# A change to a kernel

A Trainium2 kernel in Tile for eight cores. Each change is traced through the code before it is run; then its result is given, and at the end why.

## The inputs

From the reference program:

~~~python
D_MODEL = 1024
BATCH = 1
SEQ = 2048
DEPTH = 1
CHUNK = 64
SSD_HEADS = 16
SSD_HEAD_DIM = 64
SSD_INNER = SSD_HEADS * SSD_HEAD_DIM
SSD_GROUPS = 2
SSD_STATE = 128
SSD_CONV = 4
SSD_SCAN_CHUNK = CHUNK
CONV_DIM = SSD_INNER + 2 * SSD_GROUPS * SSD_STATE
SB_HEADS = 16
SB_HEAD_DIM = 64
SB_INNER = SB_HEADS * SB_HEAD_DIM
SB_BLOCK = 128
N_BRANCH = 2
IN_SIZES = (SSD_INNER, CONV_DIM, SSD_HEADS, SB_INNER, SB_INNER, SB_INNER, SB_INNER, N_BRANCH * D_MODEL)
IN_COLS = sum(IN_SIZES)
EPS = 1e-6
kernel_name = "hybrid_ssd_stickbreaking_gated_block"
_drawn_inputs = setup_float32
def setup_float32(seed: int = 0) -> dict:
    key = jax.random.key(0)
    ks = jax.random.split(key, 16)
    f32 = jnp.float32
    x = jax.random.normal(ks[0], (BATCH, SEQ, D_MODEL), f32)
    norm_pre = 1.0 + 0.05 * jax.random.normal(ks[1], (DEPTH, D_MODEL), f32)
    w_in = jax.random.normal(ks[2], (DEPTH, D_MODEL, IN_COLS), f32) * D_MODEL ** -0.5
    b_gate = 0.02 * jax.random.normal(ks[3], (DEPTH, N_BRANCH * D_MODEL), f32)
    conv_w = jax.random.normal(ks[4], (DEPTH, SSD_CONV, CONV_DIM), f32) * SSD_CONV ** -0.5
    conv_b = 0.02 * jax.random.normal(ks[5], (DEPTH, CONV_DIM), f32)
    u = jax.random.uniform(ks[6], (DEPTH, SSD_HEADS), f32)
    dt0 = jnp.exp(u * (math.log(0.1) - math.log(0.001)) + math.log(0.001))
    dt_bias = dt0 + jnp.log(-jnp.expm1(-dt0))
    a_log = jnp.log(jax.random.uniform(ks[7], (DEPTH, SSD_HEADS), f32, 1.0, 16.0))
    d_skip = 1.0 + 0.05 * jax.random.normal(ks[8], (DEPTH, SSD_HEADS), f32)
    ssd_norm = 1.0 + 0.05 * jax.random.normal(ks[9], (DEPTH, SSD_INNER), f32)
    w_ssd_proj = jax.random.normal(ks[10], (DEPTH, SSD_INNER, D_MODEL), f32) * SSD_INNER ** -0.5
    w_sb_proj = jax.random.normal(ks[11], (DEPTH, SB_INNER, D_MODEL), f32) * SB_INNER ** -0.5
    w_out = jax.random.normal(ks[12], (DEPTH, D_MODEL, D_MODEL), f32) * D_MODEL ** -0.5
    norm_post = 1.0 + 0.05 * jax.random.normal(ks[13], (DEPTH, D_MODEL), f32)
    return {"x": x, "norm_pre": norm_pre, "w_in": w_in, "b_gate": b_gate,
            "conv_w": conv_w, "conv_b": conv_b, "dt_bias": dt_bias, "a_log": a_log,
            "d_skip": d_skip, "ssd_norm": ssd_norm, "w_ssd_proj": w_ssd_proj,
            "w_sb_proj": w_sb_proj, "w_out": w_out, "norm_post": norm_post}
def setup_float32(seed=0):
    import zlib
    import numpy as np
    out = dict(_drawn_inputs(seed))
    spreads = {}
    factors = {'b_gate': 8.0, 'conv_b': 2.862, 'd_skip': 3.058}
    for name, (base, spread) in spreads.items():
        noise = np.random.default_rng([zlib.crc32(name.encode()), seed]).standard_normal(out[name].shape)
        drawn = base * np.exp(spread * noise) if base else spread * noise
        out[name] = __import__('jax').numpy.asarray(drawn.astype(out[name].dtype))
    for name, factor in factors.items():
        out[name] = (out[name] * factor).astype(out[name].dtype)
    return out
def setup_inputs():
    return {k: jnp.asarray(v).astype(jnp.bfloat16) for k, v in setup_float32(0).items()}
~~~

## The kernel

This version passes the check below. Parts that the changes do not touch are left out, as marked.

~~~python
import concourse.bass as bass
from concourse import mybir
from contextlib import ExitStack
F32 = mybir.dt.float32
BF = mybir.dt.bfloat16
FP16 = mybir.dt.float16
AF = mybir.ActivationFunctionType
OP = mybir.AluOpType
# ... lines 9 to 14 stand in the diff
class K:
    def __init__(self, tc, ins, outs, es):
        self.tc, self.nc, self.ins = tc, tc.nc, ins
        self.x = ins["x"][0]
        self.w_in = ins["w_in"][0].rearrange("(k p) n -> p k n", p=128)
        self.out = outs[0][0]
        self.const = es.enter_context(tc.sbuf_pool(name="const", bufs=1))
        self.wp = es.enter_context(tc.sbuf_pool(name="wp", bufs=1))
        self.act = es.enter_context(tc.sbuf_pool(name="act", bufs=1))
        self.work = es.enter_context(tc.sbuf_pool(name="work", bufs=1))
        self.ps_z = es.enter_context(tc.psum_pool(name="psz", bufs=4))
        self.ps_av = es.enter_context(tc.psum_pool(name="psav", bufs=2))
        self.ps_m = es.enter_context(tc.psum_pool(name="psm", bufs=2))
    def misc(self, name="m", dt=F32, n=512):
        return self.ps_m.tile([128, n], dt, name=name, tag="m")
    def run(self):
        nc = self.nc
# ... lines 32 to 81 stand in the diff
    def loads(self):
        nc, ins = self.nc, self.ins
        const, wp = self.const, self.wp
        pid = nc.sync.partition_id()
        self.pid = pid
        self.xo = [self.work.tile([128, 1024], BF, name=f"xo{i}", tag=f"hn{i}") for i in range(2)]
        self.xh = self.work.tile([6, 1024], BF, name="xh", tag="seg1")
        for hf in range(2):
            nc.sync.dma_start(out=self.xo[hf][:], in_=self.x[bass.ds(pid * 128 + hf * 1024, 128), :])
        for hf in range(2):
            off = (pid * 128 + 2045) % 2048 if hf == 0 else pid * 128 + 1021
            nc.sync.dma_start(out=self.xh[hf * 3:hf * 3 + 3, :], in_=self.x[bass.ds(off, 3), :])
        npre = const.tile([128, 8], BF, name="npre")
        nc.scalar.dma_start(out=npre[:], in_=ins["norm_pre"][0].rearrange("(k p) -> p k", p=128))
        self.npre = npre
        cwBC = const.tile([128, 4, 4], BF, name="cwBC")
        cbBC = const.tile([128, 4], BF, name="cbBC")
# ... lines 99 to 102 left out
        ones_f = const.tile([128, 128], F32, name="ones_f")
        nc.gpsimd.memset(ones_f[:], 1.0)
        self.ones_f = ones_f
        flags = const.tile([6, 8], F32, name="flags")
        nc.gpsimd.affine_select(out=flags[:], in_=ones_f[0:6, 0:8], pattern=[[4, 8]], compare_op=OP.is_gt,
                                fill=0.0, base=-2, channel_multiplier=1)
        self.hmask = const.tile([6, 1], F32, name="hmask")
        nc.sync.dma_start(out=self.hmask[:], in_=flags[:, bass.ds(pid, 1)])
        dtb = const.tile([128, 2], BF, name="dtb")
        alog = const.tile([128, 2], BF, name="alog")
        dsk = const.tile([128, 2], BF, name="dsk")
        for t, nm in ((alog, "a_log"), (dtb, "dt_bias"), (dsk, "d_skip")):
            nc.sync.dma_start(out=t[:], in_=ins[nm][:, bass.ds(pid * 2, 2)].to_broadcast([128, 2]))
        self.dtb, self.dsk, self.alog = dtb, dsk, alog
        wBC = wp.tile([128, 8, 512], BF, name="wBC", tag="wBC")
# ... lines 118 to 121 left out
        ones = const.tile([128, 128], BF, name="ones")
        nc.vector.tensor_copy(ones[:], ones_f[:])
        self.ones = ones
        def sel(name, dt, op, mult, step):
            t = const.tile([128, 128], dt, name=name)
            nc.gpsimd.affine_select(out=t[:], in_=ones_f[:], pattern=[[step, 128]], compare_op=op,
                                    fill=0.0, base=0, channel_multiplier=mult)
            return t
        self.ident = sel("ident", BF, OP.is_equal, 1, -1)
        epst = const.tile([128, 1], F32, name="epst")
        nc.vector.memset(epst[:], EPS)
        self.epst = epst
# ... lines 134 to 136 left out
        self.tri_ld = sel("tri_ld", BF, OP.is_ge, -1, 1)
# ... lines 138 to 151 left out
    def slab(self, name, off, t=None):
        if t is None:
            t = self.wp.tile([128, 8, 128], BF, name=name)
        self.nc.sync.dma_start(out=t[:, :, 0:128], in_=self.w_in[:, :, bass.ds(self.pid * 128 + off, 128)])
        return t
    def loads2(self):
        nc, ins, const, wp, pid = self.nc, self.ins, self.const, self.wp, self.pid
        wv = wp.tile([128, 8, 130], BF, name="wv")
        nc.vector.tensor_copy(wv[0:1, 0, 0:1], self.hown[0:1, 0, 0, 0:1])
        self.wv = self.slab("wv", 4624, wv)
        nc.sync.dma_start(out=wv[:, :, 128:130], in_=self.w_in[:, :, bass.ds(pid * 2 + 2560, 2)])
        self.wxs = self.slab("wxs", 1024)
        self.wz = self.slab("wz", 0)
        self.wzb = self.slab("wzb", 5648)
        cw = const.tile([128, 4], BF, name="cw")
        cbrow = const.tile([128, 128], BF, name="cbrow")
        nc.vector.memset(cbrow[:], 0.0)
        nc.sync.dma_start(out=cw[:], in_=ins["conv_w"][0].rearrange("t c -> c t")[bass.ds(pid * 128, 128), :])
        nc.sync.dma_start(out=cbrow[0:1, :], in_=ins["conv_b"][:, bass.ds(pid * 128, 128)])
        self.cbrow = cbrow
        cwf = self.cwf
        diag = const.tile([128, 4, 128], BF, name="diag")
        self.diag = diag
        nc.vector.tensor_copy(cwf[:, 0, :], cw[:])
        for t in range(4):
            nc.gpsimd.tensor_tensor(diag[:, t, :], self.ident[:], cwf[:, 0, t:t + 1].to_broadcast([128, 128]), OP.mult)
    def loads3(self):
        nc, ins, const, wp = self.nc, self.ins, self.const, self.wp
        wg = wp.tile([128, 4, 8, 512], BF, name="wg", tag="big")
        self.wg = wg
        nc.vector.tensor_copy(wg[0:1, 0, 0, 0:1], self.hown[0:1, 1, 0, 0:1])
        for i in range(4):
            nc.sync.dma_start(out=wg[:, i], in_=self.w_in[:, :, 6672 + i * 512: 6672 + (i + 1) * 512])
        bg = const.tile([128, 16], BF, name="bg")
        nc.sync.dma_start(out=bg[:], in_=ins["b_gate"][0].rearrange("(m p) -> p m", p=128))
        snorm = const.tile([128, 8], BF, name="snorm")
# ... lines 188 to 194 stand in the diff
        nc, work, act = self.nc, self.work, self.act
        nc.scalar.preload_act_table_set(T_EXP)
        hown = act.tile([128, 2, 8, 128], BF, name="hown", tag="hown")
        self.hown = hown
        self.hT = []
# ... lines 200 to 202 left out
        for hf in range(2):
            junk = work.tile([128, 1024], BF, name="junk", tag="junk")
            nc.scalar.activation(junk[:], self.xo[hf][:], AF.Square, accum_out=ss[:, hf:hf + 1])
            nc.scalar.activation(rs[:, hf:hf + 1], ss[:, hf:hf + 1], AF.Ln, bias=self.epst[:], scale=1.0 / 1024)
            nc.scalar.activation(rs[:, hf:hf + 1], rs[:, hf:hf + 1], AF.Exp, scale=-0.5)
            hn = self.xo[hf]
            nc.vector.tensor_scalar(hn[:], hn[:], rs[:, hf:hf + 1], None, OP.mult)
            pt = self.misc("pt", BF, 1024)
            for k in range(8):
                nc.tensor.transpose(pt[:, k * 128:(k + 1) * 128], hn[:, k * 128:(k + 1) * 128], self.ident[:])
            nc.vector.tensor_tensor(hown[:, hf], pt[:].rearrange("p (k r) -> p k r", k=8),
                                    self.npre[:].unsqueeze(2).to_broadcast([128, 8, 128]), OP.mult)
            ht = self.wp.tile([128, 8, 8, 128], BF, name=f"hT{hf}", tag=f"hT{hf}")
            self.hT.append(ht)
            self.allgather(ht[:].rearrange("p r k l -> p r (k l)"), hown[:, hf].rearrange("p k l -> p (k l)"), ht[:])
            if hf == 0:
# ... lines 219 to 222 left out
        junk = work.tile([128, 1024], BF, name="junk", tag="junk")
        nc.scalar.activation(junk[0:6, :], xh[:], AF.Square, accum_out=ss[0:6, 2:3])
        nc.scalar.activation(rs[0:6, 2:3], ss[0:6, 2:3], AF.Ln, bias=self.epst[0:6], scale=1.0 / 1024)
        nc.scalar.activation(rs[0:6, 2:3], rs[0:6, 2:3], AF.Exp, scale=-0.5)
        nc.scalar.activation(self.aneg[:], self.alog[:], AF.Exp)
        nc.vector.tensor_scalar(self.aneg[:], self.aneg[:], -1.0, None, OP.mult)
        hh = xh
        nc.vector.tensor_scalar(hh[:], xh[:], rs[0:6, 2:3], self.hmask[:], OP.mult, OP.mult)
        pt = self.misc("pth", BF, 1024)
        for k in range(8):
            nc.tensor.transpose(pt[:, k * 6:(k + 1) * 6], hh[:, k * 128:(k + 1) * 128], self.ident[0:6, 0:6])
        hal = act.tile([128, 8, 6], BF, name="hal")
        nc.vector.tensor_tensor(hal[:], pt[:, 0:48].rearrange("p (k r) -> p k r", k=8),
                                self.npre[:].unsqueeze(2).to_broadcast([128, 8, 6]), OP.mult)
        bcxa = work.tile([128, 4, 2, 131], BF, name="bcxa", tag="seg0")
        bcx = []
        for b in range(4):
            p = self.misc("pbc")
            for k in range(8):
                nc.tensor.matmul(p[:, 0:256].rearrange("p (h l) -> p h l", h=2), self.wBC[:, k, b * 128:(b + 1) * 128],
                                 hown[:, :, k, :], start=(k == 0), stop=(k == 7))
# ... lines 244 to 248 left out
            bcx.append(t)
        nc.scalar.preload_act_table_set(T_SILU)
        src = self.wp.tile([128, 8, 2, 256], BF, name="bcsrc", tag="wBC")
        for b in range(4):
            p = self.misc("pbcc")
# ... lines 254 to 257 left out
            nc.scalar.activation(src[:, 4 * g, w, :], p[:, 0:256], AF.Silu, bias=self.cbBC[:, b:b + 1])
            nc.gpsimd.tensor_copy(src[:, 4 * g + 1:4 * g + 4, w, :], src[:, 4 * g:4 * g + 1, w, :].to_broadcast([128, 3, 256]))
        self.BCT = act.tile([128, 8, 2, 256], BF, name="BCT")
        self.alltoall(self.BCT[:].rearrange("p r a b -> p r (a b)"), src[:].rearrange("p r a b -> p r (a b)"), self.BCT[:])
    def allgather(self, dst, src, whole):
        with self.tc.collective(replica_groups=GROUPS, shared_outs=[whole], sems=1) as cc:
            inc = cc.remote_dma_broadcast_einops(dst, src, remote_sem=cc.sems[0], repeat="R p f -> S p R f")
            cc.wait_inc(cc.sems[0], inc, acquire=[whole])
    def alltoall(self, dst, src, whole):
# ... lines 267 to 278 stand in the diff
                for k in range(8):
                    nc.tensor.matmul(pg[:, mm * 256:(mm + 1) * 256].rearrange("p (h l) -> p h l", h=2),
                                     self.wg[:, m // 4, k, (m % 4) * 128:(m % 4 + 1) * 128], self.hown[:, :, k, :],
# ... lines 282 to 288 stand in the diff
        self.w_ssd, self.w_sb = wpr[:, 0], wpr[:, 1]
# ... lines 290 to 298 stand in the diff
    def proj(self, w, c, name):
        nc = self.nc
        p = self.misc(name)
        for k in range(8):
# ... lines 303 to 309 stand in the diff
        def pk():
            p = self.proj(self.wk, c, "pk")
            t = act.tile([128, 512], BF, name=f"k{c}")
            nc.vector.tensor_copy(t[:], p[:])
            s["k"] = t
        def pq():
            p = self.proj(self.wq, c, "pq")
            for h in range(2):
                hs = slice(h * 64, (h + 1) * 64)
                nc.vector.tensor_copy(self.qp[c % 2][h][hs, :], p[hs, :])
        def pv(b2):
            if b2 == 0:
                s["v"] = act.tile([128, 4, 2, 65], BF, name=f"v{c}")
                nc.gpsimd.memset(s["v"][:, :, :, 64:65], -1.0)
                s["dtr"] = work.tile([128, 4, 2], F32, name="dtr", bufs=2)
            pv = self.misc("pv")
            for bb in range(2):
                r = (c % 2) * 4 + b2 * 2 + bb
                for k in range(8):
                    nc.tensor.matmul(pv[:, bb * 130:(bb + 1) * 130], self.hT[hf][:, r, k, :], self.wv[:, k, :],
                                     start=(k == 0), stop=(k == 7))
            pvv = pv[:, 0:260].rearrange("p (b n) -> p b n", b=2)
# ... lines 332 to 337 stand in the diff
            if c == 0:
                nc.gpsimd.memset(t[:, 0:3], 0.0)
            else:
                nc.gpsimd.tensor_copy(t[:, 0:3], self.st[c - 1]["xbc"][:, 512:515])
            nc.vector.tensor_copy(t[:, 3:515], p[:])
            s["xbc"] = t
        def conv():
            t = s["xbc"]
            p = self.misc("pxc")
            for b in range(4):
                sl = p[:, b * 128:(b + 1) * 128]
                for tt in range(4):
# ... lines 350 to 372 stand in the diff
                              start=start, stop=stop)
    def sp_stage(self, c):
        nc, work = self.nc, self.work
        s = self.st[c]
        dt = work.tile([128, 4, 2], F32, name="dt", bufs=2)
        nc.scalar.activation(dt[:], s["dtr"][:], AF.Softplus)
        s["dt"] = dt
        s["sp"] = {}
        for j in range(4 * c + 4):
            q0 = max(0, j - 4 * c)
            w = 512 - 128 * q0
            for h in range(2):
                z = self.ps_z.tile([128, 512], F32, name="z", tag="z")
                self.z_mm(z, c, j, h, w, q0, True, True)
                sp = work.tile([128, w], FP16, name=f"sp{w}", bufs=26 if w == 512 else 2)
                nc.scalar.activation(sp[:], z[:, :w], AF.Softplus, scale=0.125)
                if j >= 4 * c:
# ... lines 390 to 400 stand in the diff
        nc, work = self.nc, self.work
        s = self.st[c]
        q0 = max(0, j - 4 * c)
        w = 512 - 128 * q0
        for h in range(2):
# ... lines 406 to 408 left out
            wt = work.tile([128, 512], BF, name="wt", bufs=4)
            nc.scalar.activation(wt[:, :w], z[:, :w], AF.Exp, scale=0.125)
            if j >= 4 * c:
                nc.gpsimd.affine_select(out=wt[:, 0:128], in_=wt[:, 0:128], pattern=[[1, 128]],
                                        compare_op=OP.is_gt, fill=0.0, base=0, channel_multiplier=-1)
# ... lines 414 to 419 stand in the diff
        n = 4 - q0
        for h in range(2):
            wt, acc = s["wt"].pop((j, h)), s["acc"][h]
            av = self.ps_av.tile([128, 4, 65], F32, name="av")
            for qb in range(q0, 4):
                nc.tensor.matmul(av[:, qb, :], wt[:, (qb - q0) * 128:(qb - q0 + 1) * 128],
                                 self.st[cj]["v"][:, jj, h, :], start=True, stop=True)
            if j == 0:
                nc.vector.tensor_copy(acc[:], av[:, :, 0:64])
            else:
                E = work.tile([128, 4], F32, name="E", bufs=4)
                nc.vector.tensor_scalar(E[:, q0:4], av[:, q0:4, 64], 1.0, None, OP.add)
                nc.gpsimd.tensor_tensor(acc[:, q0:4, :], acc[:, q0:4, :], E[:, q0:4].unsqueeze(2).to_broadcast([128, n, 64]), OP.mult)
                nc.vector.tensor_tensor(acc[:, q0:4, :], acc[:, q0:4, :], av[:, q0:4, 0:64], OP.add)
    def o_finish(self, c):
        nc, s = self.nc, self.st[c]
        obf = self.work.tile([128, 4, 128], BF, name="obf", bufs=1)
        for h in range(2):
            nc.vector.tensor_copy(obf[:, :, h * 64:(h + 1) * 64], s["acc"][h][:])
# ... lines 439 to 449 stand in the diff
        ahl = work.tile([128, 2, 4, 2], BF, name="ahl")
        nc.vector.tensor_copy(ahl[:, 0], adt[:])
        nc.vector.tensor_tensor(ahl[:, 1], adt[:], ahl[:, 0], OP.subtract)
        pa = self.misc("pa")
        for i in range(2):
            nc.tensor.matmul(pa[:, 0:8], self.tri_ld[:], ahl[:, i].rearrange("p a b -> p (a b)"), start=(i == 0), stop=(i == 1))
        for i in range(2):
            nc.tensor.matmul(pa[:, 8:16], self.ones[:], ahl[:, i].rearrange("p a b -> p (a b)"), start=(i == 0), stop=(i == 1))
        acs = work.tile([128, 2, 8], F32, name="acs")
# ... lines 459 to 481 stand in the diff
            nc.tensor.transpose(pb[:, b * 128:(b + 1) * 128], self.BCT[:, R, 0, hf * 128:(hf + 1) * 128], self.ident[:])
# ... lines 483 to 501 stand in the diff
        nc.scalar.activation(wst[:], wst[:], AF.Exp)
        dcy = work.tile([128, 4, 2, 128], BF, name="dcy", tag="dcy")
        for h in range(2):
            nc.scalar.activation(dcy[:, :, h, :], s["seg"][h][:], AF.Exp)
        eac = work.tile([128, 512], BF, name="eac")
        nc.scalar.activation(eac[:], s["bcs"][:], AF.Exp)
        nc.vector.tensor_tensor(wst[:], wst[:], dt[:].rearrange("p a b -> p (a b)"), OP.mult)
        nc.gpsimd.affine_select(out=dcy[:], in_=dcy[:], pattern=[[0, 8], [1, 128]], compare_op=OP.is_ge,
# ... lines 510 to 523 stand in the diff
        S_list = []
        for b in range(4):
            S_list.append(self.S_bf)
            if c == 3 and b == 3:
                break
            Sn = work.tile([128, 128], F32, name="Sn", bufs=2)
            Sb = work.tile([128, 128], BF, name="Sb", bufs=6)
            if self.S_prev is None:
                nc.vector.tensor_copy(Sn[:], pst[:, 0:128])
            else:
                for h in range(2):
                    nc.vector.scalar_tensor_tensor(Sn[:, h * 64:(h + 1) * 64], self.S_prev[:, h * 64:(h + 1) * 64],
                                                   dec[:, b * 2 + h:b * 2 + h + 1],
# ... lines 537 to 550 stand in the diff
            for h in range(2):
# ... lines 552 to 637 stand in the diff
        with tc.manual_schedule(engines={mybir.EngineType.Activation}):
            k.run()
~~~

## The check

Each version is built for the chip and then run in the instruction-level simulator with its race detector on. The run must end, and the outputs must be finite and agree with the reference within bounds. A version can fail by a data race, a semaphore race, a deadlock, NaN or inf, wrong values, a read of memory that it has not written, or a refusal by the build. The simulator fills memory that was never written with NaN and refuses most reads of bytes that still belong to an earlier tile. Tile gives a tile its slot at its first write; tiles of one tag take their slots in the order in which the code first writes them, while other ready work may be reordered; a deadlock over slots is found when the kernel is built.

## Change 1, to the kernel above

~~~diff
--- before.py
+++ after.py
@@ -9,6 +9,7 @@
 GROUPS = [list(range(8))]
 EPS = 1e-6
 T_SILU = "silu_and_others"
+T_TANH = "exp_and_others"
 T_EXP = "natural_log_exp_and_others"
 def input_shard_spec():
     return {}
@@ -32,50 +33,70 @@
         self.loads()
         self.prologue()
         self.st = [dict() for _ in range(4)]
-        self.g_h = [self.act.tile([128, 8, 128], BF, name=f"g{i}", tag=f"g{i}") for i in range(2)]
-        self.o_h = [self.act.tile([128, 8, 128], BF, name=f"o{i}", tag=f"o{i}") for i in range(2)]
         self.S_prev = self.S_bf = None
         self.ax, self.tl = {}, {}
-        self.fill = []
-        for f in self.proj_pieces(0):
+        self.gA = self.act.tile([128, 8, 128], BF, name="gA")
+        self.oA = self.act.tile([128, 8, 128], BF, name="oA")
+        kqv = [self.kqv_pieces(c) for c in range(4)]
+        xz = [self.xz_pieces(c) for c in range(4)]
+        gate = self.gate_pieces()
+        for f in kqv[0]:
             f()
         for c in range(4):
-            self.silu_stage(c)
+            n = 4 * c + 4
+            if c == 1:
+                ht, pid = self.hT[1], self.pid
+                for i in range(2):
+                    nc.sync.dma_start(out=self.hown[:, 1, :, i * 64:(i + 1) * 64],
+                                      in_=ht[:, bass.ds(pid // 2 + 4 * i, 1), :, bass.ds((pid % 2) * 64, 64)].rearrange("p a k l -> p (a k) l"))
             if c == 2:
                 self.load_wout()
+            fill = self.weave(xz[c], self.ssd_pre_steps(c))
+            if c == 1:
+                fill = self.weave(fill, gate[0:2])
+            if c == 2:
+                fill = self.weave(gate[6:8], fill)
+            self.set_fill(fill, n)
+            self.sp_stage(c)
+            self.pump(99)
+            if c == 2:
+                self.load_wtail()
+            fill = self.ssd_post_steps(c)
             if c < 3:
-                self.fill += self.proj_pieces(c + 1)
-            if c < 2:
-                g = self.gate_pieces(c)
-                self.fill = [f for p in zip(self.fill, g) for f in p] + self.fill[len(g):] + g[len(self.fill):]
-            n = 4 * c + 4
-            slots = 2 * n
-            self.rate = len(self.fill) / (1.5 * n + 1.0)
-            self.credit = 0.0
-            self.sp_stage(c)
+                fill = self.weave(fill, kqv[c + 1])
+            if c == 1:
+                fill = self.weave(fill, gate[2:6])
+            if c == 3:
+                t0 = self.tail_pieces(0)
+                fill = [f for p in zip(fill[:4], t0[:3] + [lambda: None]) for f in p] + fill[4:]
+                fill += t0[3:] + self.tail_pieces(1) + self.tail_pieces(2)[:2]
+            self.set_fill(fill, n)
+            self.nc.scalar.preload_act_table_set(T_TANH)
+            self.exp_begin(c)
             self.exp_a(c, 0)
+            self.silus(c)
             for j in range(n):
+                if c == 3 and j == 1:
+                    self.gate_tanh(99)
+                    self.nc.scalar.preload_act_table_set(T_EXP)
                 if j + 1 < n:
                     self.exp_a(c, j + 1)
-                if j == 1:
-                    self.ssd_post(c)
-                    if c % 2 == 1:
-                        self.exchange(c // 2, "S")
-                    if c == 3:
-                        self.fill = self.tail_pieces(0) + self.tail_pieces(1)[:3]
-                        self.rate = len(self.fill) / (n - 3.0)
-                self.pump()
+                self.pump(1)
                 self.exp_b(c, j)
             self.pump(99)
             self.o_finish(c)
-            if c % 2 == 1:
-                self.exchange(c // 2, "O")
-            if c == 1:
-                self.load_wtail()
-        for f in self.tail_pieces(1)[3:]:
+            if c > 0:
+                self.exchange(c - 1, "O")
+        for f in self.tail_pieces(2)[2:]:
             f()
-    def pump(self, n=None):
-        self.credit += self.rate if n is None else n
+    @staticmethod
+    def weave(a, b):
+        items = [((i + 0.5) / len(a), 0, f) for i, f in enumerate(a)] + [((i + 0.5) / len(b), 1, f) for i, f in enumerate(b)]
+        return [f for _, _, f in sorted(items, key=lambda t: t[:2])]
+    def set_fill(self, fill, slots):
+        self.fill, self.credit, self.rate = list(fill), 0.999, len(fill) / slots
+    def pump(self, n):
+        self.credit += self.rate * n
         while self.credit >= 1 and self.fill:
             self.credit -= 1
             self.fill.pop(0)()
@@ -188,7 +209,9 @@
         nc.sync.dma_start(out=snorm[:], in_=ins["ssd_norm"][0].rearrange("(k p) -> p k", p=128))
         npost = const.tile([128, 1024], BF, name="npost")
         nc.sync.dma_start(out=npost[:], in_=ins["norm_post"][:, :].to_broadcast([128, 1024]))
-        self.snorm, self.npost = snorm, npost
+        self.npost = npost
+        self.snf = const.tile([128, 8], F32, name="snf")
+        nc.vector.tensor_copy(self.snf[:], snorm[:])
         self.bgf = const.tile([128, 16], F32, name="bgf")
         nc.vector.tensor_copy(self.bgf[:], bg[:])
     def prologue(self):
@@ -267,12 +290,13 @@
         with self.tc.collective(replica_groups=GROUPS, shared_outs=[whole], sems=1) as cc:
             inc = cc.remote_dma_broadcast_einops(dst, src, remote_sem=cc.sems[0], rearrange="R P S F -> S P R F")
             cc.wait_inc(cc.sems[0], inc, acquire=[whole])
-    def gate_pieces(self, part):
+    def gate_pieces(self):
         nc = self.nc
-        if part == 0:
-            self.th = self.act.tile([128, 16, 256], BF, name="th", tag="th")
-        th = self.th
+        self.gt = []
         def piece(m2):
+            if m2 == 0:
+                self.th = self.act.tile([128, 16, 256], BF, name="th", tag="th")
+            th = self.th
             pg = self.misc("pg")
             for mm in range(2):
                 m = m2 * 2 + mm
@@ -282,7 +306,8 @@
                                      start=(k == 0), stop=(k == 7))
             nc.vector.tensor_tensor(th[:, m2 * 2:m2 * 2 + 2, :], pg[:].rearrange("p (a b) -> p a b", a=2),
                                     self.bgf[:, m2 * 2:m2 * 2 + 2].unsqueeze(2).to_broadcast([128, 2, 256]), OP.add)
-        return [lambda m2=m2: piece(m2) for m2 in range(part * 4, part * 4 + 4)]
+            self.gt.append(m2)
+        return [lambda m2=m2: piece(m2) for m2 in range(8)]
     def load_wtail(self):
         nc = self.nc
         wpr = self.wp.tile([128, 2, 8, 1024], BF, name="wpr", tag="big")
@@ -290,9 +315,12 @@
         nc.sync.dma_start(out=self.w_ssd, in_=self.ins["w_ssd_proj"][0].rearrange("(k p) n -> p k n", p=128))
         nc.sync.dma_start(out=self.w_sb, in_=self.ins["w_sb_proj"][0].rearrange("(k p) n -> p k n", p=128))
         for k in range(8):
-            nc.gpsimd.tensor_tensor(self.w_ssd[:, k, :], self.w_ssd[:, k, :], self.snorm[:, k:k + 1].to_broadcast([128, 1024]), OP.mult)
-    def gate_tanh(self):
-        self.nc.scalar.activation(self.th[:], self.th[:], AF.Tanh, scale=0.5)
+            nc.vector.tensor_scalar(self.w_ssd[:, k, :], self.w_ssd[:, k, :], self.snf[:, k:k + 1], None, OP.mult)
+    def gate_tanh(self, n):
+        for _ in range(min(n, len(self.gt))):
+            m2 = self.gt.pop(0)
+            t = self.th[:, m2 * 2:m2 * 2 + 2, :]
+            self.nc.scalar.activation(t, t, AF.Tanh, scale=0.5)
     def load_wout(self):
         self.w_out = self.wp.tile([128, 8, 1024], BF, name="w_out", tag="hT0")
         self.nc.sync.dma_start(out=self.w_out[:], in_=self.ins["w_out"][0].rearrange("(k p) n -> p k n", p=128))
@@ -303,7 +331,7 @@
             nc.tensor.matmul(p[:].rearrange("p (r l) -> p r l", r=4), w[:, k, :],
                              self.hT[c // 2][:, (c % 2) * 4:(c % 2) * 4 + 4, k, :], start=(k == 0), stop=(k == 7))
         return p
-    def proj_pieces(self, c):
+    def kqv_pieces(self, c):
         nc, act, work = self.nc, self.act, self.work
         s = self.st[c]
         hf = c // 2
@@ -332,6 +360,10 @@
             nc.vector.tensor_copy(s["v"][:, b2 * 2:b2 * 2 + 2, :, 0:64], pvv[:, :, 0:128].rearrange("p b (h d) -> p b h d", h=2))
             nc.vector.tensor_tensor(s["dtr"][:, b2 * 2:b2 * 2 + 2, :], pvv[:, :, 128:130],
                                     self.dtb[:].unsqueeze(1).to_broadcast([128, 2, 2]), OP.add)
+        return [pk, pq, lambda: pv(0), lambda: pv(1)]
+    def xz_pieces(self, c):
+        nc, act, work = self.nc, self.act, self.work
+        s = self.st[c]
         def pxs():
             p = self.proj(self.wxs, c, "pxs")
             t = act.tile([128, 515], BF, name="xbc", bufs=2)
@@ -350,23 +382,21 @@
                     nc.tensor.matmul(sl, t[:, b * 128 + tt:b * 128 + tt + 128], self.diag[:, tt, :], start=(tt == 0), stop=False)
                 nc.tensor.matmul(sl, self.row0[:], self.cbrow[:], start=False, stop=True)
             xs = work.tile([128, 4, 2, 64], BF, name="xs", bufs=2)
-            nc.vector.tensor_copy(xs[:].rearrange("p a b c -> p (a b c)"), p[:])
+            nc.vector.tensor_scalar(xs[:].rearrange("p a b c -> p (a b c)"), p[:], 0.5, None, OP.mult)
             s["xs"] = xs
         def pz(nm, w):
             p = self.proj(w, c, "p" + nm)
             t = work.tile([128, 512], BF, name=nm, bufs=2)
-            nc.vector.tensor_copy(t[:], p[:])
+            nc.vector.tensor_scalar(t[:], p[:], 0.5, None, OP.mult)
             s[nm] = t
-        return [pk, pq, lambda: pv(0), lambda: pv(1), pxs, lambda: pz("zs", self.wz), conv, lambda: pz("zb", self.wzb)]
-    def silu_stage(self, c):
+        return [pxs, lambda: pz("zs", self.wz), conv, lambda: pz("zb", self.wzb)]
+    def silus(self, c):
         nc, s = self.nc, self.st[c]
-        nc.scalar.preload_act_table_set(T_SILU)
         xs = s["xs"][:].rearrange("p a b c -> p (a b c)")
-        nc.scalar.activation(xs, xs, AF.Silu)
-        nc.scalar.activation(s["zs"][:], s["zs"][:], AF.Silu)
-        nc.scalar.activation(s["zb"][:], s["zb"][:], AF.Silu)
-        if c == 2:
-            self.gate_tanh()
+        for x in (xs, s["zs"][:], s["zb"][:]):
+            th = self.work.tile([128, 512], BF, name="sth", bufs=1)
+            nc.scalar.activation(th[:], x, AF.Tanh)
+            nc.vector.scalar_tensor_tensor(x, th[:], 1.0, x, OP.add, OP.mult)
     def z_mm(self, z, c, j, h, w, q0, start, stop):
         cj, jj = j // 4, j % 4
         self.nc.tensor.matmul(z[:, :w], self.st[cj]["k"][:, jj * 128:(jj + 1) * 128], self.qp[c % 2][h][:, q0 * 128:512],
@@ -390,11 +420,9 @@
                     nc.gpsimd.affine_select(out=sp[:, 0:128], in_=sp[:, 0:128], pattern=[[1, 128]],
                                             compare_op=OP.is_gt, fill=0.0, base=0, channel_multiplier=-1)
                 s["sp"][j, h] = sp
-            if j == 1:
-                self.ssd_pre(c)
-            self.credit += self.rate / 2
-            self.pump(0)
-        nc.scalar.preload_act_table_set(T_EXP)
+            self.pump(1)
+    def exp_begin(self, c):
+        work, s = self.work, self.st[c]
         s["acc"] = [work.tile([128, 4, 64], F32, name=f"acc{h}", bufs=1) for h in range(2)]
         s["wt"] = {}
     def exp_a(self, c, j):
@@ -414,6 +442,7 @@
             s["wt"][j, h] = wt
     def exp_b(self, c, j):
         nc, work = self.nc, self.work
+        self.gate_tanh(1)
         s = self.st[c]
         q0 = max(0, j - 4 * c)
         cj, jj = j // 4, j % 4
@@ -439,11 +468,18 @@
         pt = self.misc("pto", BF, 1024)
         for qb in range(4):
             nc.tensor.transpose(pt[:, qb * 128:(qb + 1) * 128], obf[:, qb, :], self.ident[:])
-        nc.vector.tensor_tensor(self.o_h[c // 2][:, (c % 2) * 4:(c % 2) * 4 + 4, :].rearrange("p a b -> p (a b)"),
-                                pt[:, 0:512], s["zb"][:], OP.mult)
-    def ssd_pre(self, c):
+        nc.vector.tensor_tensor(self.half_dst("O", c), pt[:, 0:512], s["zb"][:], OP.mult)
+    def half_dst(self, kind, c):
+        if c < 2:
+            t = self.gA if kind == "S" else self.oA
+            return t[:, c * 4:c * 4 + 4, :].rearrange("p a b -> p (a b)")
+        t = self.act.tile([128, 8, 64], BF, name=f"src{kind}{c}", tag=f"src{kind}")
+        self.st[c]["src" + kind] = t
+        return t[:].rearrange("p a b -> p (a b)")
+    def ssd_pre_steps(self, c):
+        return [lambda: self.pre0(c), lambda: self.pre1(c, 0), lambda: self.pre1(c, 1), lambda: self.pre2(c)]
+    def pre0(self, c):
         nc, work, s = self.nc, self.work, self.st[c]
-        hf = c // 2
         dt = s["dt"]
         adt = work.tile([128, 4, 2], F32, name="adt")
         nc.vector.tensor_tensor(adt[:], dt[:], self.aneg[:].unsqueeze(1).to_broadcast([128, 4, 2]), OP.mult)
@@ -459,23 +495,26 @@
         nc.vector.tensor_copy(acs[:].rearrange("p a b -> p (a b)"), pa[:, 0:16])
         wst = work.tile([128, 8], F32, name="wst")
         nc.vector.tensor_tensor(wst[:], acs[:, 1], acs[:, 0], OP.subtract)
-        s["acs"], s["wst"] = acs, wst
+        s["acs"], s["wst"], s["ahl"] = acs, wst, ahl
         s["seg"] = []
-        s["bc"] = []
-        bcs = work.tile([128, 512], F32, name="bcs", tag="yo")
-        for h in range(2):
-            p = self.misc("pbcast")
-            for b in range(4):
-                for i in range(2):
-                    nc.tensor.matmul(p[:, b * 128:(b + 1) * 128], ahl[:, i, b, h:h + 1].to_broadcast([128, 128]),
-                                     self.tri_ld[:], start=(i == 0), stop=(i == 1))
-            nc.vector.tensor_copy(bcs[h * 64:(h + 1) * 64, :], p[h * 64:(h + 1) * 64, :])
-            seg = work.tile([128, 4, 128], F32, name=f"seg{h}", tag=f"seg{h}")
-            for b in range(4):
-                nc.vector.tensor_scalar(seg[:, b, :], p[:, b * 128:(b + 1) * 128],
-                                        acs[:, 0, b * 2 + h:b * 2 + h + 1], 0.0, OP.subtract, OP.min)
-            s["seg"].append(seg)
-        s["bcs"] = bcs
+        s["bcs"] = work.tile([128, 512], F32, name="bcs", tag="yo")
+    def pre1(self, c, h):
+        nc, work, s = self.nc, self.work, self.st[c]
+        acs, ahl, bcs = s["acs"], s["ahl"], s["bcs"]
+        p = self.misc("pbcast")
+        for b in range(4):
+            for i in range(2):
+                nc.tensor.matmul(p[:, b * 128:(b + 1) * 128], ahl[:, i, b, h:h + 1].to_broadcast([128, 128]),
+                                 self.tri_ld[:], start=(i == 0), stop=(i == 1))
+        nc.vector.tensor_copy(bcs[h * 64:(h + 1) * 64, :], p[h * 64:(h + 1) * 64, :])
+        seg = work.tile([128, 4, 128], F32, name=f"seg{h}", tag=f"seg{h}")
+        for b in range(4):
+            nc.vector.tensor_scalar(seg[:, b, :], p[:, b * 128:(b + 1) * 128],
+                                    acs[:, 0, b * 2 + h:b * 2 + h + 1], 0.0, OP.subtract, OP.min)
+        s["seg"].append(seg)
+    def pre2(self, c):
+        nc, work, s = self.nc, self.work, self.st[c]
+        hf = c // 2
         pb = self.misc("pbt", BF, 1024)
         for b in range(4):
             R = (c % 2) * 4 + b
@@ -483,19 +522,13 @@
         Bn = work.tile([128, 4, 128], BF, name="Bn")
         nc.vector.tensor_copy(Bn[:].rearrange("p a b -> p (a b)"), pb[:, 0:512])
         s["Bn"] = Bn
-        xs = s["xs"]
-        xdt = work.tile([128, 4, 2, 128], BF, name="xdt", tag="xdt")
-        nc.gpsimd.memset(xdt[:, :, 0, 64:128], 0.0)
-        nc.gpsimd.memset(xdt[:, :, 1, 0:64], 0.0)
-        for h in range(2):
-            nc.gpsimd.tensor_tensor(xdt[:, :, h, h * 64:(h + 1) * 64], xs[:, :, h, :],
-                                    dt[:, :, h:h + 1].to_broadcast([128, 4, 64]), OP.mult)
-        xd = work.tile([128, 4, 2, 64], BF, name="xd")
-        nc.gpsimd.tensor_tensor(xd[:], xs[:], self.dsk[:].unsqueeze(1).unsqueeze(3).to_broadcast([128, 4, 2, 64]), OP.mult)
-        s["xdt"], s["xd"] = xdt, xd
-    def ssd_post(self, c):
+    def ssd_post_steps(self, c):
+        return [lambda: self.post0(c), lambda: self.post1(c), lambda: self.post2(c), lambda: self.post3(c), lambda: self.post4(c)]
+    def bt(self, c, b, w):
+        hf = c // 2
+        return self.BCT[:, (c % 2) * 4 + b, w, hf * 128:(hf + 1) * 128]
+    def post0(self, c):
         nc, work, s = self.nc, self.work, self.st[c]
-        hf = c // 2
         acs, wst, dt, xs = s["acs"], s["wst"], s["dt"], s["xs"]
         dec = work.tile([128, 8], F32, name="dec")
         nc.scalar.activation(dec[:], acs[:, 1], AF.Exp)
@@ -510,14 +543,28 @@
                                 fill=0.0, base=0, channel_multiplier=-1)
         xw = work.tile([128, 4, 2, 64], BF, name="xw")
         nc.gpsimd.tensor_tensor(xw[:], xs[:], wst[:].rearrange("p (a b) -> p a b", a=4).unsqueeze(3).to_broadcast([128, 4, 2, 64]), OP.mult)
-        def bt(b, w):
-            return self.BCT[:, (c % 2) * 4 + b, w, hf * 128:(hf + 1) * 128]
+        xdt = work.tile([128, 4, 2, 128], BF, name="xdt", tag="xdt")
+        nc.gpsimd.memset(xdt[:, :, 0, 64:128], 0.0)
+        nc.gpsimd.memset(xdt[:, :, 1, 0:64], 0.0)
+        for h in range(2):
+            nc.gpsimd.tensor_tensor(xdt[:, :, h, h * 64:(h + 1) * 64], xs[:, :, h, :],
+                                    dt[:, :, h:h + 1].to_broadcast([128, 4, 64]), OP.mult)
+        xd = work.tile([128, 4, 2, 64], BF, name="xd")
+        nc.gpsimd.tensor_tensor(xd[:], xs[:], self.dsk[:].unsqueeze(1).unsqueeze(3).to_broadcast([128, 4, 2, 64]), OP.mult)
+        s["xdt"], s["xd"], s["dec"], s["eac"], s["dcy"], s["xw"] = xdt, xd, dec, eac, dcy, xw
+    def post1(self, c):
+        nc, work, s = self.nc, self.work, self.st[c]
+        dcy = s["dcy"]
         psc = self.misc("psc")
         for b in range(4):
-            nc.tensor.matmul(psc[:, b * 128:(b + 1) * 128], bt(b, 0), bt(b, 1), start=True, stop=True)
+            nc.tensor.matmul(psc[:, b * 128:(b + 1) * 128], self.bt(c, b, 0), self.bt(c, b, 1), start=True, stop=True)
         attn = work.tile([128, 4, 2, 128], BF, name="attn", tag="attn")
         nc.vector.tensor_tensor(attn[:], dcy[:],
                                 psc[:].rearrange("p (a l) -> p a l", a=4).unsqueeze(2).to_broadcast([128, 4, 2, 128]), OP.mult)
+        s["attn"] = attn
+    def post2(self, c):
+        nc, work, s = self.nc, self.work, self.st[c]
+        xw, dec = s["xw"], s["dec"]
         pst = self.misc("pst")
         for b in range(4):
             nc.tensor.matmul(pst[:, b * 128:(b + 1) * 128], s["Bn"][:, b, :], xw[:, b].rearrange("p a b -> p (a b)"), start=True, stop=True)
@@ -537,14 +584,22 @@
                                                    pst[:, b * 128 + h * 64:b * 128 + (h + 1) * 64], OP.mult, OP.add)
             nc.gpsimd.tensor_copy(Sb[:], Sn[:])
             self.S_prev, self.S_bf = Sn, Sb
+        s["S"] = S_list
+    def post3(self, c):
+        nc, work, s = self.nc, self.work, self.st[c]
+        S_list, eac = s["S"], s["eac"]
         po = self.misc("po")
         yo = work.tile([128, 512], F32, name="yo", tag="yo")
         b0 = 1 if c == 0 else 0
         if c == 0:
             nc.gpsimd.memset(yo[:, 0:128], 0.0)
         for b in range(b0, 4):
-            nc.tensor.matmul(po[:, b * 128:(b + 1) * 128], S_list[b][:], bt(b, 1), start=True, stop=True)
+            nc.tensor.matmul(po[:, b * 128:(b + 1) * 128], S_list[b][:], self.bt(c, b, 1), start=True, stop=True)
         nc.vector.tensor_tensor(yo[:, b0 * 128:512], po[:, b0 * 128:512], eac[:, b0 * 128:512], OP.mult)
+        s["yo"] = yo
+    def post4(self, c):
+        nc, s = self.nc, self.st[c]
+        yo, attn = s["yo"], s["attn"]
         py = self.misc("py")
         for b in range(4):
             sl = slice(b * 128, (b + 1) * 128)
@@ -552,86 +607,96 @@
                 nc.tensor.matmul(py[:, sl], s["xdt"][:, b, h, :], attn[:, b, h, :], start=(h == 0), stop=False)
             nc.tensor.matmul(py[:, sl], s["xd"][:, b].rearrange("p a b -> p (a b)"), self.ident[:], start=False, stop=True)
         nc.vector.tensor_tensor(yo[:], py[:], yo[:], OP.add)
-        nc.gpsimd.tensor_tensor(self.g_h[hf][:, (c % 2) * 4:(c % 2) * 4 + 4, :].rearrange("p a b -> p (a b)"), yo[:], s["zs"][:], OP.mult)
-    def exchange(self, hf, kind):
-        i = "SO".index(kind)
-        src = (self.g_h, self.o_h)[i][hf]
-        if hf == 0:
-            if i == 0:
-                self.a0 = self.act.tile([128, 2, 8, 128], BF, name="a0", tag="hown")
-            dst = self.a0[:, i]
+        nc.gpsimd.tensor_tensor(self.half_dst("S", c), yo[:], s["zs"][:], OP.mult)
+        if c > 0:
+            self.exchange(c - 1, "S")
+    def exchange(self, rd, kind):
+        if rd == 0:
+            src = self.gA if kind == "S" else self.oA
+            if kind == "S":
+                self.a0 = self.act.tile([128, 2, 8, 128], BF, name="a0")
+            dst = self.a0[:, "SO".index(kind)]
         else:
-            dst = self.act.tile([128, 8, 128], BF, name="a1" + kind, tag=f"{'go'[i]}0")[:]
-        self.ax[hf, kind] = dst
+            src = self.st[rd + 1]["src" + kind]
+            dst = self.act.tile([128, 8, 64], BF, name=f"a{rd}{kind}", tag="aO" if kind == "O" else f"aS{rd}")[:]
+        self.ax[rd, kind] = dst
         self.alltoall(dst, src[:], dst)
-    def tail_pieces(self, hf):
-        t = self.tl.setdefault(hf, {})
-        return [lambda: self.tail_a(hf, t), lambda: self.tail_b(hf, t, 0, 0), lambda: self.tail_b(hf, t, 0, 1),
-                lambda: self.tail_b(hf, t, 1, 0), lambda: self.tail_b(hf, t, 1, 1), lambda: self.tail_c(hf, t, 0),
-                lambda: self.tail_c(hf, t, 1), lambda: self.tail_d(hf, t)]
-    def tail_a(self, hf, t):
+    def rows(self, rd):
+        return (128, slice(0, 128)) if rd == 0 else (64, slice(64 + 64 * rd, 128 + 64 * rd))
+    def tail_pieces(self, rd):
+        t = self.tl.setdefault(rd, {})
+        nb = 2 if rd == 0 else 1
+        return ([lambda: self.tail_a(rd, t)] + [lambda i=i, mh=mh: self.tail_b(rd, t, i, mh) for i in range(2) for mh in range(nb)]
+                + [lambda: self.tail_c(rd, t, 0), lambda: self.tail_c(rd, t, 1), lambda: self.tail_d(rd, t)])
+    def tail_a(self, rd, t):
         nc, work = self.nc, self.work
-        aS = self.ax[hf, "S"]
-        xr = work.tile([128, 1024], BF, name="xr", tag="hn0")
-        nc.sync.dma_start(out=xr[:], in_=self.x[bass.ds(self.pid * 128 + hf * 1024, 128), :])
-        sq = work.tile([128, 8, 128], BF, name="sq", tag="hn1")
+        aS = self.ax[rd, "S"]
+        n = self.rows(rd)[0]
+        r0 = self.pid * n + (0 if rd == 0 else 512 * (rd + 1))
+        xr = work.tile([n, 1024], BF, name="xr", tag="hn0")
+        nc.sync.dma_start(out=xr[:], in_=self.x[bass.ds(r0, n), :])
+        sq = work.tile([128, 8, n], BF, name="sq", tag="hn1")
         nc.vector.tensor_tensor(sq[:], aS, aS, OP.mult)
         p = self.misc("pss")
         for gi in range(2):
             for r in range(4):
-                nc.tensor.matmul(p[:, gi * 128:(gi + 1) * 128], self.ones[:], sq[:, gi * 4 + r, :], start=(r == 0), stop=(r == 3))
+                nc.tensor.matmul(p[:, gi * n:(gi + 1) * n], self.ones[:], sq[:, gi * 4 + r, :], start=(r == 0), stop=(r == 3))
         rstd = work.tile([128, 256], F32, name="rstd")
-        nc.scalar.activation(rstd[:], p[:, 0:256], AF.Ln, bias=self.epst[:], scale=1.0 / 512)
-        nc.scalar.activation(rstd[:], rstd[:], AF.Exp, scale=-0.5)
-        aN = work.tile([128, 8, 128], BF, name="aN", tag="dcy")
+        nc.scalar.activation(rstd[:, 0:2 * n], p[:, 0:2 * n], AF.Ln, bias=self.epst[:], scale=1.0 / 512)
+        nc.scalar.activation(rstd[:, 0:2 * n], rstd[:, 0:2 * n], AF.Exp, scale=-0.5)
+        aN = work.tile([128, 8, n], BF, name="aN")
         for gi in range(2):
             nc.vector.tensor_tensor(aN[:, gi * 4:gi * 4 + 4, :], aS[:, gi * 4:gi * 4 + 4, :],
-                                    rstd[:, gi * 128:(gi + 1) * 128].unsqueeze(1).to_broadcast([128, 4, 128]), OP.mult)
+                                    rstd[:, gi * n:(gi + 1) * n].unsqueeze(1).to_broadcast([128, 4, n]), OP.mult)
         t["xr"], t["aN"] = xr, aN
-    def tail_b(self, hf, t, i, mh):
+    def tail_b(self, rd, t, i, mh):
         nc, work, th = self.nc, self.work, self.th
-        src, w = ((t["aN"], self.w_ssd), (self.ax.get((hf, "O")), self.w_sb))[i]
+        n, cols = self.rows(rd)
+        nm = 4 if rd == 0 else 8
+        src, w = ((t["aN"], self.w_ssd), (self.ax.get((rd, "O")), self.w_sb))[i]
         if i == 1 and mh == 0:
-            t["mg"] = work.tile([128, 8, 128], BF, name="mg", tag="attn")
-        rows = slice(hf * 128, hf * 128 + 128)
+            t["mg"] = work.tile([128, 8, n], BF, name="mg", tag="attn")
         p = self.misc("pyp")
-        for m4 in range(4):
-            m = mh * 4 + m4
+        for m4 in range(nm):
+            m = mh * nm + m4
             for r in range(8):
-                nc.tensor.matmul(p[:, m4 * 128:(m4 + 1) * 128], w[:, r, m * 128:(m + 1) * 128], src[:, r, :], start=(r == 0), stop=(r == 7))
-        tt = work.tile([128, 4, 128], F32, name=f"tg{i}{mh}", tag=f"seg{mh}" if i == 0 else "tg1")
-        nc.vector.scalar_tensor_tensor(tt[:], th[:, i * 8 + mh * 4:i * 8 + mh * 4 + 4, rows], 1.0,
-                                       p[:].rearrange("p (a b) -> p a b", a=4), OP.add, OP.mult)
+                nc.tensor.matmul(p[:, m4 * n:(m4 + 1) * n], w[:, r, m * 128:(m + 1) * 128], src[:, r, :], start=(r == 0), stop=(r == 7))
+        tt = work.tile([128, nm, n], F32, name=f"tg{rd}{i}{mh}", tag=f"seg{mh}" if i == 0 else "tg1")
+        nc.vector.scalar_tensor_tensor(tt[:], th[:, i * 8 + mh * nm:i * 8 + mh * nm + nm, cols], 1.0,
+                                       p[:].rearrange("p (a b) -> p a b", a=nm), OP.add, OP.mult)
         t[i, mh] = tt
         if i == 1:
-            nc.vector.tensor_tensor(t["mg"][:, mh * 4:mh * 4 + 4, :], t[0, mh][:], tt[:], OP.add)
-    def tail_c(self, hf, t, nh):
+            nc.vector.tensor_tensor(t["mg"][:, mh * nm:mh * nm + nm, :], t[0, mh][:], tt[:], OP.add)
+    def tail_c(self, rd, t, nh):
         nc, work = self.nc, self.work
+        n = self.rows(rd)[0]
         if nh == 0:
-            t["s2"] = work.tile([128, 2], F32, name="s2")
+            t["s2"] = work.tile([n, 2], F32, name="s2")
         p = self.misc("pout")
         for m in range(8):
-            nc.tensor.matmul(p[:], t["mg"][:, m, :], self.w_out[:, m, nh * 512:(nh + 1) * 512], start=(m == 0), stop=(m == 7))
-        jk = work.tile([128, 512], BF, name="jk", tag="junk")
-        nc.scalar.activation(jk[:], p[:], AF.Square, accum_out=t["s2"][:, nh:nh + 1])
+            nc.tensor.matmul(p[0:n, :], t["mg"][:, m, :], self.w_out[:, m, nh * 512:(nh + 1) * 512], start=(m == 0), stop=(m == 7))
+        jk = work.tile([n, 512], BF, name="jk", tag="junk")
+        nc.scalar.activation(jk[:], p[0:n, :], AF.Square, accum_out=t["s2"][:, nh:nh + 1])
         t["po", nh] = p
-    def tail_d(self, hf, t):
+    def tail_d(self, rd, t):
         nc, work = self.nc, self.work
+        n = self.rows(rd)[0]
         s2, xr = t["s2"], t["xr"]
-        r2 = work.tile([128, 1], F32, name="r2")
+        r2 = work.tile([n, 1], F32, name="r2")
         nc.vector.tensor_tensor(r2[:], s2[:, 0:1], s2[:, 1:2], OP.add)
-        nc.scalar.activation(r2[:], r2[:], AF.Ln, bias=self.epst[:], scale=0.25 / 1024)
+        nc.scalar.activation(r2[:], r2[:], AF.Ln, bias=self.epst[0:n], scale=0.25 / 1024)
         nc.scalar.activation(r2[:], r2[:], AF.Exp, scale=-0.5)
         nc.vector.tensor_scalar(r2[:], r2[:], 0.5, None, OP.mult)
-        res = work.tile([128, 1024], BF, name="res", tag="xdt")
+        res = work.tile([n, 1024], BF, name="res", tag="xdt")
         for nh in range(2):
             sl = slice(nh * 512, (nh + 1) * 512)
-            rt = work.tile([128, 512], F32, name="rt", tag="yo")
-            nc.vector.scalar_tensor_tensor(rt[:], t["po", nh][:], r2[:], self.npost[:, sl], OP.mult, OP.mult)
+            rt = work.tile([n, 512], F32, name="rt", tag="yo")
+            nc.vector.scalar_tensor_tensor(rt[:], t["po", nh][0:n, :], r2[:], self.npost[0:n, sl], OP.mult, OP.mult)
             nc.vector.tensor_tensor(res[:, sl], rt[:], xr[:, sl], OP.add)
-        ev = self.wp.tile([128, 8, 1024], BF, name="ev", tag="hT1")[:]
+        ev = self.wp.tile([n, 8, 1024], BF, name="ev", tag="hT1")[:]
         self.allgather(ev, res[:], ev)
-        nc.sync.dma_start(out=self.out[hf * 1024:(hf + 1) * 1024, :].rearrange("(r p) d -> p r d", p=128), in_=ev)
+        g0 = 0 if rd == 0 else 512 * (rd + 1)
+        nc.sync.dma_start(out=self.out[g0:g0 + 8 * n, :].rearrange("(r p) d -> p r d", p=n), in_=ev)
 def kernel(tc, ins, outs):
     with ExitStack() as es:
         k = K(tc, ins, outs, es)
~~~

### Trace

1. The diff, hunk by hunk.
 - Constants: `T_TANH` is added.
 - `run`: `g_h`/`o_h` (tags g0, g1, o0, o1) go, `gA`/`oA` come. A DMA rewrites `hown[:, 1]` at c=1, and the fill lists, `weave` and the order of `load_wtail` are new.
 - `loads3`: `snf` [128,8] F32.
 - Gate: lazy `th`, queue `gt`; `gate_tanh(n)` works on slices.
 - `load_wtail`: the scale moves to `nc.vector`.
 - Projections: split into `kqv_pieces` and `xz_pieces`; xs, zs, zb are stored halved.
 - `silus`: tanh form through `sth`.
 - `sp_stage`/`exp_begin`/`exp_b`: the preload and `ssd_pre` leave, `gate_tanh(1)` enters.
 - `half_dst`: tags srcS, srcO.
 - SSD: split into pre0..2 and post0..4; xdt and xd move to post0.
 - `exchange`: `a0` has its own tag; new tags aO, aS1, aS2.
 - Tail: three rounds of n = 128, 64, 64 rows; `aN` leaves tag dcy.

2. Does the refreshed `hown` match the new rows? Core pid owns 1024+64·pid and 1536+64·pid. In `hT[1]` these are block `pid // 2 + 4 * i`, offset `(pid % 2) * 64`. For pid=5: i=0 gives block 2, offset 64, so 1024+320 = 1024+64·5. `rows(1)` is 128:192 and `rows(2)` is 192:256, the same columns. The DMA is written before gate[0:2] enters the fill. Merging a=1 with k matches strides (8·128=1024). Indices agree.

3. Are the exchanges and outputs indexed alike? Round 0 sends `gA[:, r]`, tokens 128r. Round 1 sends `srcS` [128,8,64], tokens 1024+64r. `r0 = pid*64 + 512*(rd+1)` gives 1024 and 1536; `g0` is the same, with `p=n`. These agree.

4. Is every name set before use? The c=3 fill is post0, tail_a, post1, b00, post2, b01, post3, none, post4, then the rest of round 0, round 1 and two pieces of round 2. `ax[0,"S"]` and `ax[0,"O"]` come in c=1, `ax[1,*]` in c=2, and `ax[2,"S"]` from post4(3), ahead of tail_a(2). `ax[2,"O"]` is set before `tail_pieces(2)[2:]` runs. In sp_stage, `dt` is written before the first `pump(1)`, so pre0 has it. `silus` follows `pump(99)`, so xs, zs, zb exist; post0 is pumped later.

5. Is the SiLU right? x = u/2 is stored, th = tanh(x), and (th+1)·x = u·sigmoid(u). The elementwise operation is in place on exactly the same elements. Correct.

6. Gate tanh: gates 0..5 are emitted in c=1 and 6..7 in c=2's sp stage. exp_b takes one per j over 8+12 trips, so all eight are emitted before c=3. `load_wtail` follows `pump(99)`, so the last `wg` reader precedes the first `wpr` write of tag big. Activation tables: the Trainium skill says a compiler pass normally loads the set a function needs, so the dropped SILU preload does not change values.

7. Can slots of tag m (two PSUM banks) lock? tail_c(0) and tail_c(1) hold both until tail_d; the three are adjacent in every fill, and exp_a/exp_b use psz and psav. Tag yo: bcs is last read in post0, yo follows in post3, rt after post4. Tag attn: mg comes after post4. Tag seg0: post0 reads before b00. No cycle appears.

8. Partial partitions: at n=64, tail_b fills 8·64=512 fp32, one bank. tail_c writes `p[0:n]` and `epst`/`npost` are sliced to n. Legal.

9. Space. SBUF growth in bytes:
 - act: −8192 (g, o) + 4096 (gA, oA) + 4096 (a0, formerly in hown's slot) + 2048 (srcS, srcO) + 3072 (aO, aS1, aS2) = +5120.
 - work: sth 1024 + aN 2048 = +3072.
 - const: snf 32.
 - Sum: +8224.

 Does that fit? The total is near the limit, so it is added up.
 - wp: wBC 8192, wv 2080, wxs/wz/wzb/wk/wq 5·2048=10240, big 32768, hT0+hT1 32768. Total 86048.
 - act after, with qp counted in: hown 4096, BCT 8192, th 8192, xbc 2·1030=2060, k 4096, v 4·1040=4160, hal 96, qp 4·1024=4096, gA+oA 4096, a0 4096, src 2048, a 3072. Total 48300.
 - work after: hn 4096, junk 2048, seg0 2096 (bcxa), seg1 2048, sp 26·1024+1536+1024+512=29696, wt 4096, acc 2048, obf 1024, xs/zs/zb 6144, dcy+attn+xdt 6144, xd+xw+Bn+eac 4096, yo 2048, Sn 1024, Sb 1536, tg1 2048, rstd 1024, sth 1024, aN 2048. Total 74288; small tiles (dt, dtr, acs, E and others) add about 400.
 - const, printed: npost 2048, diag 1024, ones_f 512, ones/ident/tri_ld/cbrow 1024, the rest about 260. Total about 4870.

 Sum: 86048+48300+74288+400+4870 = about 213,900.

10. The limit: the Trainium skill's SBUF page gives 224 KiB active less 16 KiB of DMA-descriptor scratch, about 208 KiB usable, 212,992 bytes. The sum is about 900 over it. Left-out constants (row0, cwf, the remaining selection matrices) only add. The declarations of wk, wq and qp are left out too; their shapes come from `w[:, k, :]` in `proj` and from `qp[c % 2][h]` being sliced `q0 * 128:512` beside a BF k. Four such BF tiles are 4096 bytes.

11. Cross-check against the passing version: 213,900 − 8224 = about 205,700, some 7300 under the limit before unseen constants, consistent with its passing. Growth of 8224 exceeds that margin. Could a tag be shared to shrink the new total? `a0` has no tag, so it no longer uses hown's slot; hown must live on for the gates. `aN` no longer uses dcy's slot. `aS1` and `aS2` are separate names. No printed slot was made smaller except g/o, already counted. The excess stands, though it is thin and hangs on the qp estimate and the "about" in the limit.

12. Remaining places. The `w_ssd` scale uses a [128,1] F32 pointer scalar on VectorE, which is legal. The `hown` DMA rewrites bytes the earlier allgather sent from; the parent let `a0` take that same slot over, so Tile has that dependency to order. `ev` at n=64 reuses tag hT1 after the previous output DMA. None shows a fault.

13. Weighing: indices, order, slots and arithmetic close in steps 2 to 8. The only fault is space, met at build time before any run. The margin is about 1 KiB plus unseen constants, so the forecast is a refusal for lack of SBUF. If the real limit is looser, the kernel should pass; its riskiest access is then the `hown` rewrite, closed by its place ahead of gate[0:2].

Verdict before the run: the build refuses it (chance of passing: 46 in 100).

### Result

The version was refused by the build.

~~~text
ValueError: Not enough space for pool "work" with 73.125 kb per partition, max_allocated=0 in MemoryType.SB. There was 70.4375 kb per partition left
Pool allocated at kernel.py:30
~~~

## Trying a fix

Steps 9 to 11 found this: the message's pool "work" needs 73.125 kb with 70.4375 kb left, 2752 bytes short. The change's untagged `aN` (2048) and `sth` (1024) account for 3072 of it; idle slots of tags yo and junk can hold them.

~~~diff
--- before.py
+++ after.py
@@ -395,5 +395,5 @@
         xs = s["xs"][:].rearrange("p a b c -> p (a b c)")
         for x in (xs, s["zs"][:], s["zb"][:]):
-            th = self.work.tile([128, 512], BF, name="sth", bufs=1)
+            th = self.work.tile([128, 512], BF, name="sth", tag="junk")
             nc.scalar.activation(th[:], x, AF.Tanh)
             nc.vector.scalar_tensor_tensor(x, th[:], 1.0, x, OP.add, OP.mult)
@@ -645,5 +645,5 @@
         nc.scalar.activation(rstd[:, 0:2 * n], p[:, 0:2 * n], AF.Ln, bias=self.epst[:], scale=1.0 / 512)
         nc.scalar.activation(rstd[:, 0:2 * n], rstd[:, 0:2 * n], AF.Exp, scale=-0.5)
-        aN = work.tile([128, 8, n], BF, name="aN")
+        aN = work.tile([128, 8, n], BF, name="aN", tag="yo")
         for gi in range(2):
             nc.vector.tensor_tensor(aN[:, gi * 4:gi * 4 + 4, :], aS[:, gi * 4:gi * 4 + 4, :],
~~~

"work" drops to 70.125 kb, 320 bytes under what is left. Tag yo runs bcs, aN, yo, rt without overlap: the last tail_b reader of round 0's aN precedes post3, and later rounds alternate aN and rt. Tag junk is idle between the prologue and tail_c. The thin margin is exact; the remaining risk is a fault hidden behind the build error, such as the `hown` rewrite or the new collectives. Chance of passing: 74 in 100.

The patched version passed the check.

The pass confirms that the space fits, with 320 bytes to spare, and shows no hidden fault in the `hown` rewrite or the collectives in the check; the patched version was not run on a chip. The patch cures the fault and keeps the change. It gives up overlap: `post3` now waits for round 0's readers of `aN`, and a later `aN` for the previous `rt`. Neither hunk was tested alone.

## Why change 1 failed

The rule comes from the message: a pool must fit in what the pools opened before it leave, and `work` is the last SBUF pool opened. Before the change, `a0` shared `hown`'s slot and `aN` shared `dcy`'s, and 5,472 bytes were to spare. The change adds 8,224 over `act`, `work` and `const`, so both its own growth and that of the earlier pools count against `work`.

On a chip. The build refuses this version, so no program exists and nothing reaches a chip.

The trace in hindsight. The forecast of a refusal was right. Steps 9 and 10 decided it by adding the tiles in bytes, and step 11 checked the growth; these hold. The excess of "about 900" was stated before left-out constants; the message gives 2,752. The spare room before the change was 5,472, below the "some 7300" counted without them. The `wk`, `wq` and `qp` shapes rested on inference from their uses, and the limit on a rounded figure.

The result settles only that the space is too small. The patched version's pass supports steps 2 to 8 on order, indexing and arithmetic, since it changes nothing but the slots of `sth` and `aN`.

To carry over. When a change adds tiles or gives tiles their own tags where they had shared a slot, add the net growth of every pool in bytes and compare it with the spare room; the pool refused is the first that no longer fits in what is left, here the last SBUF pool opened, even when much of the growth lies in another.
